# A change to a kernel

A Trainium2 kernel in Tile for eight cores. Each change is traced through the code before it is run; then its result is given, and at the end why.

## The inputs

From the reference program:

~~~python
D_MODEL = 1024
BATCH = 1
SEQ = 512
DEPTH = 1
CHUNK = 64
Q_BLOCK = 128
MEM_LEN = 256
HEAD_DIM = 64
BR_W = 512
N_BRANCH = 4
A_HEADS = BR_W // (2 * HEAD_DIM)
F_HEADS = BR_W // HEAD_DIM
CONV_W = BR_W
CONV_K = 31
SC_W = BR_W
SC_K = 3
IN_COLS = 3 * BR_W + (3 * BR_W + F_HEADS) + 2 * CONV_W + 3 * SC_W
X_HEADS = 4
X_HEAD_DIM = 128
X_W = X_HEADS * X_HEAD_DIM
D_FF = 2816
FFN_K = 3
EPS = 1e-6
kernel_name = "hybrid_parallel_gated_streaming_encoder"
_drawn_inputs = setup_float32
def setup_float32(seed: int = 0) -> dict:
    key = jax.random.key(0)
    ks = iter(jax.random.split(key, 48))
    L, D = DEPTH, D_MODEL
    def nrm(shape, scale):
        return jax.random.normal(next(ks), shape, jnp.float32) * scale
    def gain(shape):
        return 1.0 + nrm(shape, 0.05)
    return {
        "x": nrm((BATCH, SEQ, D), 1.0),
        "mem": nrm((BATCH, MEM_LEN, D), 1.0),
        "norm_mix_pre": gain((L, D)),
        "norm_mix_post": gain((L, D)),
        "w_in": nrm((L, D, IN_COLS), D ** -0.5),
        "b_fgt": 2.0 + nrm((L, F_HEADS), 0.1),
        "lam_q1": nrm((L, HEAD_DIM), 0.1),
        "lam_k1": nrm((L, HEAD_DIM), 0.1),
        "lam_q2": nrm((L, HEAD_DIM), 0.1),
        "lam_k2": nrm((L, HEAD_DIM), 0.1),
        "diff_norm": gain((L, 2 * HEAD_DIM)),
        "b_glu": nrm((L, 2 * CONV_W), 0.02),
        "conv_dw": nrm((L, CONV_K, CONV_W), CONV_K ** -0.5),
        "conv_dw_b": nrm((L, CONV_W), 0.02),
        "conv_ln_g": gain((L, CONV_W)),
        "conv_ln_b": nrm((L, CONV_W), 0.02),
        "sc_w": nrm((L, SC_K, SC_W), SC_K ** -0.5),
        "w_branch": nrm((L, N_BRANCH, BR_W, D), BR_W ** -0.5),
        "w_gate": nrm((L, D, N_BRANCH * D), D ** -0.5),
        "b_gate": nrm((L, N_BRANCH * D), 0.02),
        "w_out": nrm((L, D, D), D ** -0.5),
        "norm_x_pre": gain((L, D)),
        "norm_x_post": gain((L, D)),
        "norm_mem": gain((L, D)),
        "w_xq": nrm((L, D, X_W), D ** -0.5),
        "w_xkv": nrm((L, D, 2 * X_W), D ** -0.5),
        "w_xo": nrm((L, X_W, D), X_W ** -0.5),
        "norm_ffn_pre": gain((L, D)),
        "norm_ffn_post": gain((L, D)),
        "w_up": nrm((L, D, 2 * D_FF), D ** -0.5),
        "ffn_dw": nrm((L, FFN_K, 2 * D_FF), FFN_K ** -0.5),
        "ffn_dw_b": nrm((L, 2 * D_FF), 0.02),
        "w_down": nrm((L, D_FF, D), D_FF ** -0.5),
    }
def setup_float32(seed=0):
    import zlib
    import numpy as np
    out = dict(_drawn_inputs(seed))
    spreads = {}
    factors = {'b_fgt': 40.664,
     'lam_q1': 200.0,
     'lam_k2': 200.0,
     'b_glu': 7.569,
     'conv_dw_b': 4.499,
     'conv_ln_g': 2.99,
     'conv_ln_b': 8.0,
     'b_gate': 8.0,
     'ffn_dw_b': 4.171,
     'diff_norm': 3.879,
     'lam_k1': 8.0}
    for name, (base, spread) in spreads.items():
        noise = np.random.default_rng([zlib.crc32(name.encode()), seed]).standard_normal(out[name].shape)
        drawn = base * np.exp(spread * noise) if base else spread * noise
        out[name] = __import__('jax').numpy.asarray(drawn.astype(out[name].dtype))
    for name, factor in factors.items():
        out[name] = (out[name] * factor).astype(out[name].dtype)
    return out
def setup_inputs():
    return {k: jnp.asarray(v).astype(jnp.bfloat16) for k, v in setup_float32(0).items()}
~~~

## The kernel

This version passes the check below. Parts that the changes do not touch are left out, as marked.

~~~python
from concourse import mybir
import concourse.bass as bass
BF = mybir.dt.bfloat16
F32 = mybir.dt.float32
A = mybir.AluOpType
ACTF = mybir.ActivationFunctionType
AX = mybir.AxisListType
G = [list(range(8))]
EPS = 1e-6
SH = ("core_a", "core_b", "hbm")
def input_shard_spec():
    return {
        "w_branch": (None, None, None, SH),
        "w_xkv": (None, None, SH),
        "w_down": (None, SH, None),
        "conv_dw": (None, None, SH),
        "conv_dw_b": (None, SH),
        "conv_ln_g": (None, SH),
        "conv_ln_b": (None, SH),
        "sc_w": (None, None, SH),
    }
def kernel(tc, ins, outs):
    nc = tc.nc
    V, S, P, T, SY = nc.vector, nc.scalar, nc.gpsimd, nc.tensor, nc.sync
    out = outs[0]
    x, mem = ins["x"][0], ins["mem"][0]
    w_in, w_gate, w_up = ins["w_in"][0], ins["w_gate"][0], ins["w_up"][0]
    S.preload_act_table_set("natural_log_exp_and_others")
    spid = nc.sync.partition_id()
# ... lines 30 to 32 left out
    def after(i, j):
        tc.add_manual_dep(i.ins, j.ins.name, dep_sync, reason="pace")
    from contextlib import ExitStack
    with ExitStack() as es:
        C = es.enter_context(tc.sbuf_pool(name="c", bufs=1))
        W = es.enter_context(tc.sbuf_pool(name="w", bufs=1))
        K = es.enter_context(tc.sbuf_pool(name="k", bufs=1))
        R = es.enter_context(tc.sbuf_pool(name="r", bufs=2))
        PM = es.enter_context(tc.psum_pool(name="pm", bufs=4))
        PT = es.enter_context(tc.psum_pool(name="pt", bufs=2))
        PS = es.enter_context(tc.psum_pool(name="ps", bufs=2))
        def mm(shape=(128, 512), dt=F32):
            return PM.tile(list(shape), dt, tag="mm", name="mm")
        def tp(shape=(128, 1024), dt=BF):
            return PT.tile(list(shape), dt, tag="tp", name="tp")
        def sm(shape=(128, 512), dt=F32):
            return PS.tile(list(shape), dt, tag="sm", name="sm")
        stall = K.tile([16, 512], F32, name="stall")
        csall = K.tile([128, 8, 2, 256], BF, name="csall")
        afall = K.tile([128, 8, 512], BF, name="afall")
        xkvall = K.tile([128, 8, 256], BF, name="xkvall")
        mixT = K.tile([128, 8, 64], BF, name="mixT")
        hfall = K.tile([128, 8, 8, 64], BF, name="hfall")
        rsb = K.tile([128, 2, 4, 512], BF, name="rsb")
        finall = K.tile([128, 8, 512], BF, name="finall")
        cc = es.enter_context(tc.collective(
            replica_groups=G, sems=10,
            shared_outs=[stall[:], csall[:], afall[:], xkvall[:], mixT[:], hfall[:], rsb[:], finall[:]]))
        def send(sem, dst, src, acq, **kw):
            inc = cc.remote_dma_broadcast_einops(dst, src, remote_sem=cc.sems[sem], **kw)
            t = cc.last_trigger
            cc.wait_inc(cc.sems[sem], inc, acquire=[acq])
            return t
        xs = W.tile([128, 4, 1024], BF, name="xs", tag="w3")
        for t in range(4):
            SY.dma_start(out=xs[:, t, :], in_=x[t * 128:(t + 1) * 128, :])
        prow = C.tile([128, 128], BF, name="prow")
        crow = C.tile([48, 64], BF, name="crow")
        P.memset(prow[:], 0.0)
        S.dma_start(out=prow[0:8, :], in_=ins["norm_mix_pre"][0].rearrange("(k p) -> k p", p=128))
        S.dma_start(out=crow[0:31, :], in_=ins["conv_dw"][0])
        S.dma_start(out=crow[31:32, :], in_=ins["conv_dw_b"][:])
        S.dma_start(out=crow[32:34, :], in_=ins["b_glu"][0].rearrange("(u c) -> u c", u=2)[:, bass.ds(apid * 64, 64)])
        S.dma_start(out=crow[34:35, :], in_=ins["conv_ln_g"][:])
        S.dma_start(out=crow[35:36, :], in_=ins["conv_ln_b"][:])
        S.dma_start(out=crow[36:39, :], in_=ins["sc_w"][0])
        wqkv = W.tile([128, 8, 386], BF, name="wqkv", tag="w1")
        w_in_r = w_in.rearrange("(k p) c -> p k c", p=128)
        base = (spid // 4) * 1536 + (spid % 4) * 128
        for i in range(3):
            SY.dma_start(out=wqkv[:, :, i * 128:(i + 1) * 128], in_=w_in_r[:, :, bass.ds(base + i * 512, 128)])
        SY.dma_start(out=wqkv[:, :, 384:386], in_=w_in_r[:, :, bass.ds((spid % 4) * 2 + 3072, 2)])
        wcs = W.tile([128, 8, 5, 64], BF, name="wcs")
        for i in range(5):
            SY.dma_start(out=wcs[:, :, i, :], in_=w_in_r[:, :, bass.ds(spid * 64 + (3080 + i * 512), 64)])
        P.dma_start(out=prow[8:16, :], in_=ins["norm_mem"][0].rearrange("(k p) -> k p", p=128))
        P.dma_start(out=prow[16:24, :], in_=ins["norm_x_pre"][0].rearrange("(k p) -> k p", p=128))
        P.dma_start(out=prow[24:32, :], in_=ins["norm_ffn_pre"][0].rearrange("(k p) -> k p", p=128))
        SY.dma_start(out=prow[32:36, :], in_=ins["b_gate"][0].rearrange("(n c) -> n c", n=4)[:, bass.ds(spid * 128, 128)])
        P.dma_start(out=prow[36:37, :], in_=ins["diff_norm"][:])
        lamt = C.tile([1, 4, 64], BF, name="lamt")
        for i, n in enumerate(("lam_q1", "lam_k1", "lam_q2", "lam_k2")):
            P.dma_start(out=lamt[:, i, :], in_=ins[n][:])
        wg = W.tile([128, 8, 4, 128], BF, name="wg", tag="w2")
        wg_r = w_gate.rearrange("(k p) c -> p k c", p=128)
        wgl = []
        for n in range(4):
            wgl.append(SY.dma_start(out=wg[:, :, n, :], in_=wg_r[:, :, bass.ds(spid * 128 + n * 1024, 128)]))
        wb = W.tile([128, 2, 4, 128], BF, name="wb")
        wbcs = W.tile([128, 8, 128], BF, name="wbcs")
        wbr = ins["w_branch"][0]
        for n in range(2):
            SY.dma_start(out=wb[:, n, :, :], in_=wbr[n].rearrange("(k p) c -> p k c", p=128))
        for n in range(2):
            SY.dma_start(out=wbcs[n * 64:(n + 1) * 64, :, :], in_=wbr[2 + n].rearrange("(k p) c -> p k c", p=64))
        FR = 40
        bup = ins["ffn_dw"][0]
        bub = ins["ffn_dw_b"][0]
        for gv in range(2):
            for kt in range(3):
                w = 128 if kt < 2 else 96
                SY.dma_start(out=prow[FR + gv * 9 + kt * 3: FR + gv * 9 + kt * 3 + 3, 0:w],
                             in_=bup[:, bass.ds(spid * 352 + (gv * 2816 + kt * 128), w)])
                SY.dma_start(out=prow[FR + 18 + gv * 3 + kt: FR + 19 + gv * 3 + kt, 0:w],
                             in_=bub.unsqueeze(0)[:, bass.ds(spid * 352 + (gv * 2816 + kt * 128), w)])
        ident = C.tile([128, 128], BF, name="ident")
        P.memset(ident[:], 1.0)
        P.affine_select(out=ident[:], in_=ident[:], pattern=[[-1, 128]], compare_op=A.is_equal, fill=0.0, base=0, channel_multiplier=1)
        identf = C.tile([128, 128], F32, name="identf")
        V.tensor_copy(identf[:], ident[:])
        tri = C.tile([128, 512], BF, name="tri")
        P.memset(tri[:], 1.0)
        P.affine_select(out=tri[:, 0:128], in_=tri[:, 0:128], pattern=[[1, 128]], compare_op=A.is_ge, fill=0.0, base=0, channel_multiplier=-1)
        mask2 = C.tile([128, 2, 128], BF, name="mask2")
        P.memset(mask2[:], 0.0)
        P.memset(mask2[0:64, 0, 64:128], -1e30)
        P.affine_select(out=mask2[:, 1, :], in_=mask2[:, 1, :], pattern=[[-1, 128]], compare_op=A.is_ge, fill=-1e30, base=0, channel_multiplier=1)
        vgrp = vpid // 4
        mask = C.tile([128, 128], BF, name="mask")
        V.tensor_copy(mask[:].unsqueeze(1), mask2[:, bass.ds(vgrp, 1), :])
        vm2 = C.tile([128, 2, 2, 128], BF, name="vm2")
# ... lines 134 to 136 left out
        vm = C.tile([128, 2, 128], BF, name="vm")
        V.tensor_copy(vm[:].unsqueeze(1), vm2[:, bass.ds(vgrp, 1), :, :])
        ftab = C.tile([128, 2], F32, name="ftab")
        P.memset(ftab[:, 0:1], 0.0)
        P.memset(ftab[:, 1:2], 1.0)
        isF = C.tile([128, 1], F32, name="isF")
        V.tensor_copy(isF[:], ftab[:, bass.ds(vgrp, 1)])
        isA = C.tile([128, 1], F32, name="isA")
        V.tensor_scalar(isA[:], isF[:], -1.0, 1.0, A.mult, A.add)
        mhalf = C.tile([128, 256], F32, name="mhalf")
        P.memset(mhalf[:], -0.5)
        epsc = C.tile([128, 1], F32, name="epsc")
        P.memset(epsc[:], EPS)
        onef = C.tile([1, 128], F32, name="onef")
        P.memset(onef[:], 1.0)
        blk2 = C.tile([128, 2], BF, name="blk2")
        P.memset(blk2[:], 0.0)
        P.memset(blk2[0:64, 0:1], 1.0)
        P.memset(blk2[64:128, 1:2], 1.0)
        l16s = C.tile([16, 2], F32, name="l16s")
        V.tensor_reduce(l16s[:], identf[0:16, 0:16].rearrange("p (r h) -> p h r", h=2), AX.X, A.add)
        l16 = C.tile([16, 2, 64], F32, name="l16")
        V.tensor_scalar(l16[:], l16s[:].unsqueeze(2).to_broadcast([16, 2, 64]), 1.0 / 512, None, A.mult)
        pairs = C.tile([128, 64], F32, name="pairs")
        V.tensor_tensor(pairs[:], identf[:, 0:64], identf[:, 64:128], A.add)
        pair = C.tile([128, 2, 64], F32, name="pair")
        V.tensor_scalar(pair[:], pairs[:].unsqueeze(1).to_broadcast([128, 2, 64]), 1.0 / 1024, None, A.mult)
        s16 = C.tile([128, 16], F32, name="s16")
        V.tensor_reduce(s16[:], identf[:].rearrange("p (r j) -> p j r", j=16), AX.X, A.add)
        sel = C.tile([128, 4, 64], BF, name="sel")
        P.memset(sel[:], 0.0)
        for m in range(4):
            V.tensor_copy(sel[:, m, m * 16:(m + 1) * 16], s16[:])
        pp1 = tp([128, 128])
        T.transpose(pp1[:, 0:8], prow[0:8, :], ident[0:8, 0:8])
        gmix = C.tile([128, 8], F32, name="gmix")
        V.tensor_copy(gmix[:], pp1[:, 0:8])
        ccp = tp([128, 128])
        T.transpose(ccp[0:64, 0:39], crow[0:39, :], ident[0:39, 0:39])
        T.transpose(ccp[64:128, 0:39], crow[0:39, :], ident[0:39, 0:39], tile_position=(0, 64))
        ccol = C.tile([128, 39], F32, name="ccol")
        V.tensor_copy(ccol[:], ccp[:, 0:39])
        chalf = C.tile([128, 39], F32, name="chalf")
        V.tensor_scalar(chalf[:], ccol[:], 0.5, None, A.mult)
        cwb = C.tile([128, 31], BF, name="cwb")
        V.tensor_scalar(cwb[:], ccp[:, 0:31], 0.5, None, A.mult)
        diag = C.tile([128, 31, 128], BF, name="diag")
        P.tensor_tensor(diag[:, 0:16, :], ident[:].unsqueeze(1).to_broadcast([128, 16, 128]),
                        cwb[:, 0:16].unsqueeze(2).to_broadcast([128, 16, 128]), A.mult)
        V.tensor_tensor(diag[:, 16:31, :], ident[:].unsqueeze(1).to_broadcast([128, 15, 128]),
                        cwb[:, 16:31].unsqueeze(2).to_broadcast([128, 15, 128]), A.mult)
        ss = C.tile([128, 4], F32, name="ss")
        rs = C.tile([128, 4], F32, name="rs")
        hT = W.tile([128, 8, 512], BF, name="hT", tag="w4")
        xn = K.tile([128, 4, 1024], BF, name="xn", tag="b1")
        for t in range(4):
            sqj = R.tile([128, 1024], BF, name="sqj", tag="st%d" % (t % 2))
            if t % 2 == 0:
                S.activation(sqj[:], xs[:, t, :], ACTF.Square, accum_out=ss[:, t:t + 1])
            else:
                V.tensor_tensor_reduce(sqj[:], xs[:, t, :], xs[:, t, :], 1.0, 0.0, A.mult, A.add, ss[:, t:t + 1])
# ... lines 198 to 207 left out
        qT = K.tile([128, 512], BF, name="qT")
        kT = K.tile([128, 512], BF, name="kT")
# ... lines 210 to 217 left out
        v0 = K.tile([128, 4, 128], BF, name="v0")
        v1 = K.tile([128, 4, 128], BF, name="v1")
        fg = K.tile([128, 4, 2], F32, name="fg")
        for b2 in range(2):
            ps = mm([128, 2, 130])
            for bb in range(2):
                b = b2 * 2 + bb
                for k in range(8):
                    T.matmul(ps[:, bb, :], lhsT=hT[:, k, b * 128:(b + 1) * 128], rhs=wqkv[:, k, 256:386], start=(k == 0), stop=(k == 7))
            V.tensor_copy(fg[:, b2 * 2:b2 * 2 + 2, :], ps[:, :, 128:130])
            V.tensor_tensor(v0[:, b2 * 2:b2 * 2 + 2, :], ps[:, :, 0:128], vm[:, 0:1, :].to_broadcast([128, 2, 128]), A.mult)
            V.tensor_tensor(v1[:, b2 * 2:b2 * 2 + 2, :], ps[:, :, 0:128], vm[:, 1:2, :].to_broadcast([128, 2, 128]), A.mult)
        bft = C.tile([128, 2], BF, name="bft")
        SY.dma_start(out=bft[:], in_=ins["b_fgt"][:, bass.ds((spid % 4) * 2, 2)].to_broadcast([128, 2]))
        f1 = C.tile([128, 4, 2], F32, name="f1")
        V.tensor_tensor(f1[:], fg[:], bft[:].unsqueeze(1).to_broadcast([128, 4, 2]), A.add)
        fa = C.tile([128, 4, 2], F32, name="fa")
        V.scalar_tensor_tensor(fa[:], f1[:], -1.0, f1[:], A.mult, A.max)
        fe = C.tile([128, 4, 2], F32, name="fe")
        S.activation(fe[:], fa[:], ACTF.Exp, scale=-1.0)
        fl = C.tile([128, 4, 2], F32, name="fl")
        lnop = S.activation(fl[:], fe[:], ACTF.Ln, bias=1.0)
# ... lines 240 to 242 left out
        fhl = C.tile([128, 2, 4, 2], BF, name="fhl")
# ... lines 244 to 246 left out
        cb = K.tile([128, 2, 512], F32, name="cb", tag="cb")
# ... lines 248 to 259 left out
        lp = C.tile([1, 2, 64], F32, name="lp")
        V.tensor_tensor(lp[:], lamt[:].rearrange("p (a b) c -> p a b c", b=2)[:, :, 0, :],
                        lamt[:].rearrange("p (a b) c -> p a b c", b=2)[:, :, 1, :], A.mult)
        lsum = C.tile([1, 2], F32, name="lsum")
        V.tensor_reduce(lsum[:], lp[:], AX.X, A.add)
        lex = C.tile([1, 2], F32, name="lex")
        S.activation(lex[:], lsum[:], ACTF.Exp)
        nlam = C.tile([1, 1], F32, name="nlam")
# ... lines 268 to 271 left out
        coeft = C.tile([128, 2], F32, name="coeft")
        P.memset(coeft[:], 1.0)
        V.tensor_copy(coeft[:, 0:1], lps[:])
        coef = C.tile([128, 1], F32, name="coef")
# ... lines 276 to 278 left out
        pcol = C.tile([128, 64], F32, name="pcol")
        V.tensor_copy(pcol[:], pp2[:, 0:64])
        bgh = C.tile([128, 4], F32, name="bgh")
        V.tensor_scalar(bgh[:], pcol[:, 32:36], 0.5, None, A.mult)
        geff = C.tile([128, 1], F32, name="geff")
        V.tensor_scalar(geff[:], pcol[:, 36:37], 0.8, None, A.mult)
        V.tensor_scalar(geff[:], geff[:], isA[:], isF[:], A.mult, A.add)
        u2 = K.tile([128, 286], BF, name="u2")
        psg = mm([128, 2, 256])
        for i in range(2):
            for k in range(8):
                for th in range(2):
                    T.matmul(psg[th * 64:(th + 1) * 64, i, :], lhsT=wcs[:, k, i, :], rhs=hT[:, k, th * 256:(th + 1) * 256],
                             start=(k == 0), stop=(k == 7), tile_position=(0, th * 64))
        glu = K.tile([128, 256], BF, name="glu")
        gl = S.activation(glu[:], psg[:, 1, :], ACTF.Tanh, bias=chalf[:, 33:34], scale=0.5)
        after(gl, lnop)
        V.tensor_scalar(glu[:], glu[:], 1.0, None, A.add)
        P.memset(u2[0:64, 0:30], 0.0)
        V.scalar_tensor_tensor(u2[:, 30:286], psg[:, 0, :], ccol[:, 32:33], glu[:], A.add, A.mult)
        V.tensor_copy(u2[64:128, 0:30], u2[0:64, 256:286])
        yT = tp([128, 4, 128])
        pT = {}
        for i in range(4):
            L = 128 * (i + 1)
            sc = [mm(), mm()]
            for c in range(2):
                T.matmul(sc[c][:, 0:L], lhsT=qT[c * 64:(c + 1) * 64, i * 128:(i + 1) * 128], rhs=kT[c * 64:(c + 1) * 64, 0:L],
# ... lines 307 to 309 left out
            rsum = R.tile([128, 2], F32, name="rsum")
            nmx = R.tile([128, 2], F32, name="nmx")
            pe = R.tile([128, 2, 512], BF, name="pe")
            av = sm([128, 2, 128])
            for c in range(2):
                st = R.tile([128, 512], F32, name="st%d" % c)
                V.tensor_tensor_reduce(st[:, 0:L], sc[c][:, 0:L], cb[:, c, 0:L], -0.125, 3e38, A.add, A.min, nmx[:, c:c + 1])
                S.activation(pe[:, c, 0:L], st[:, 0:L], ACTF.Exp, bias=nmx[:, c:c + 1], scale=-1.0, accum_out=rsum[:, c:c + 1])
            for c in range(2):
# ... lines 319 to 321 left out
                pts = R.tile([128, 4, 128], BF, name="pts%d" % c)
# ... lines 323 to 331 left out
            ya = R.tile([128, 128], F32, name="ya")
            V.tensor_scalar(ya[:], av[:, 0, :], rsum[:, 0:1], None, A.mult)
            V.scalar_tensor_tensor(ya[:], av[:, 1, :], rsum[:, 1:2], ya[:], A.mult, A.add)
            ysq = R.tile([128, 128], F32, name="ysq")
            yss = R.tile([128, 1], F32, name="yss")
# ... lines 337 to 339 left out
            yb = R.tile([128, 128], BF, name="yb")
            V.tensor_scalar(yb[:], ya[:], yss[:], None, A.mult)
            pT[i] = yb
            yt = tp([128, 128])
            T.transpose(yt[:], yb[:], ident[:])
            if i == 0:
                afT = K.tile([128, 512], BF, name="afT")
            S.activation(afT[:, i * 128:(i + 1) * 128], yt[:], ACTF.Copy, scale=geff[:])
        pc = mm([128, 256])
        for k in range(31):
            T.matmul(pc[:], lhsT=diag[:, k, :], rhs=u2[:, k:k + 256], start=(k == 0), stop=(k == 30))
        yc = K.tile([128, 2, 256], BF, name="yc")
        V.tensor_scalar(yc[:, 0, :], pc[:], ccol[:, 31:32], None, A.add)
        V.tensor_tensor(yc[:, 1, :], yc[:, 0, :], yc[:, 0, :], A.mult)
        pst = sm([2, 512])
        T.matmul(pst[:], lhsT=blk2[:], rhs=yc[:].rearrange("p a t -> p (a t)"), start=True, stop=True)
        stm = K.tile([2, 512], F32, name="stm")
        V.tensor_copy(stm[:], pst[:])
        send(0, stall[:], stm[:], stall[:], repeat="R p f -> S (R p) f")
        psx = mm([128, 2, 256])
        psc = mm([128, 256])
        for i, dst in ((2, psx[:, 0, :]), (3, psx[:, 1, :]), (4, psc[:])):
            for k in range(8):
                for th in range(2):
                    T.matmul(dst[th * 64:(th + 1) * 64, :], lhsT=wcs[:, k, i, :], rhs=hT[:, k, th * 256:(th + 1) * 256],
                             start=(k == 0), stop=(k == 7), tile_position=(0, th * 64))
        sxb = K.tile([128, 2, 256], BF, name="sxb")
        S.copy(sxb[:], psx[:])
        w2 = K.tile([128, 258], BF, name="w2")
# ... lines 369 to 371 left out
        yS = K.tile([128, 256], BF, name="yS")
# ... lines 373 to 377 left out
        t_af = send(2, afall[:], afT[:], afall[:], repeat="R p f -> S p R f")
        gate = K.tile([128, 4, 512], BF, name="gate")
        for n in range(4):
            ps = mm()
            for k in range(8):
                T.matmul(ps[:], lhsT=wg[:, k, n, :], rhs=hT[:, k, :], start=(k == 0), stop=(k == 7))
            S.activation(gate[:, n, :], ps[:], ACTF.Tanh, bias=bgh[:, n:n + 1], scale=0.5)
            V.tensor_scalar(gate[:, n, :], gate[:, n, :], 0.5, 0.5, A.mult, A.add)
        psl = sm([128, 2, 256])
        T.matmul(psl[:].rearrange("p a t -> p (a t)"), lhsT=l16[:].rearrange("p a c -> p (a c)"), rhs=stall[:], start=True, stop=True)
        m2 = K.tile([128, 256], F32, name="m2")
        S.activation(m2[:], psl[:, 0, :], ACTF.Square)
        var = K.tile([128, 256], F32, name="var")
        V.tensor_tensor(var[:], psl[:, 1, :], m2[:], A.subtract)
        V.tensor_scalar(var[:], var[:], 0.0, EPS, A.max, A.add)
        P.tensor_tensor(var[:], var[:], mhalf[:], A.pow)
        dd = K.tile([128, 256], F32, name="dd")
        V.tensor_tensor(dd[:], yc[:, 0, :], psl[:, 0, :], A.subtract)
        V.tensor_tensor(dd[:], dd[:], var[:], A.mult)
        V.tensor_scalar(dd[:], dd[:], chalf[:, 34:35], chalf[:, 35:36], A.mult, A.add)
        tc_ = K.tile([128, 256], BF, name="tc_")
        S.activation(tc_[:], dd[:], ACTF.Tanh)
        yC = K.tile([128, 256], BF, name="yC")
        V.scalar_tensor_tensor(yC[:], tc_[:], 1.0, dd[:], A.add, A.mult)
        send(3, csall[0:64], yC[:], csall[0:64], repeat="R (h c) t -> S c R h t", sizes={"h": 2})
        ms = K.tile([128, 2, 1024], BF, name="ms", tag="cb")
        ld = SY.dma_start(out=ms[:], in_=mem.rearrange("(t p) d -> p t d", p=128))
        wxkv = W.tile([128, 8, 128], BF, name="wxkv")
        SY.dma_start(out=wxkv[:], in_=ins["w_xkv"][0].rearrange("(k p) c -> p k c", p=128))
        wo = W.tile([128, 8, 1024], BF, name="wo")
        wo_r = ins["w_out"][0].rearrange("(k p) c -> p k c", p=128)
        for k in range(4):
            ld = SY.dma_start(out=wo[:, 2 * k:2 * k + 2, :], in_=wo_r[:, 2 * k:2 * k + 2, :])
        xo_ = K.tile([128, 512], BF, name="xo_")
        for h in range(2):
            SY.dma_start(out=xo_[h * 64:(h + 1) * 64, :], in_=x[bass.ds(spid * 64, 64), h * 512:(h + 1) * 512])
        gb = {}
        for n in ("norm_mix_post", "norm_x_post", "norm_ffn_post"):
            gb[n] = C.tile([128, 512], BF, name="g_" + n)
            for h in range(2):
                SY.dma_start(out=gb[n][h * 64:(h + 1) * 64, :], in_=ins[n][:, h * 512:(h + 1) * 512].to_broadcast([64, 512]))
        late = []
        wxq = W.tile([128, 8, 512], BF, name="wxq", tag="w2")
        late.append(SY.dma_start(out=wxq[:], in_=ins["w_xq"][0].rearrange("(k p) c -> p k c", p=128)))
        wxo = W.tile([128, 4, 1024], BF, name="wxo", tag="w3")
        late.append(SY.dma_start(out=wxo[:], in_=ins["w_xo"][0].rearrange("(k p) c -> p k c", p=128)))
        wu = W.tile([128, 8, 2, 352], BF, name="wu", tag="w4")
        wu_r = w_up.rearrange("(k p) c -> p k c", p=128)
        for gv in range(2):
            late.append(SY.dma_start(out=wu[:, :, gv, :], in_=wu_r[:, :, bass.ds(spid * 352 + gv * 2816, 352)]))
        wd = W.tile([128, 3, 1024], BF, name="wd", tag="w1")
        wdn = ins["w_down"][0]
        late.append(SY.dma_start(out=wd[:, 0:2, :], in_=wdn[0:256].rearrange("(k p) c -> p k c", p=128)))
        late.append(SY.dma_start(out=wd[0:96, 2, :], in_=wdn[256:352]))
        mss = C.tile([128, 2], F32, name="mss")
        mT = K.tile([128, 8, 256], BF, name="mT")
        for t in range(2):
            sqj = R.tile([128, 1024], BF, name="sqj", tag="st%d" % (t % 2))
            S.activation(sqj[:], ms[:, t, :], ACTF.Square, accum_out=mss[:, t:t + 1])
            V.tensor_scalar(mss[:, t:t + 1], mss[:, t:t + 1], 1.0 / 1024, EPS, A.mult, A.add)
            P.tensor_tensor(mss[:, t:t + 1], mss[:, t:t + 1], mhalf[:, 0:1], A.pow)
            P.tensor_scalar(ms[:, t, :], ms[:, t, :], mss[:, t:t + 1], None, A.mult)
            pt = tp([128, 8, 128])
# ... lines 441 to 446 left out
        xkvm = K.tile([128, 256], BF, name="xkvm")
        S.copy(xkvm[:], px[:])
        send(4, xkvall[:], xkvm[:], xkvall[:], repeat="R p f -> S p R f")
        mix = K.tile([128, 512], BF, name="mix")
# ... lines 451 to 456 left out
        for n in range(2):
            pr = R.tile([128, 512], BF, name="prc%d" % n, tag="pe")
# ... lines 459 to 461 left out
        for n in range(2):
            ps = mm()
            for k in range(4):
                T.matmul(ps[:], lhsT=wb[:, n, k, :], rhs=afall[:, n * 4 + k, :], start=(k == 0), stop=(k == 3))
            pr = R.tile([128, 512], BF, name="pra%d" % n, tag="pts0")
            V.tensor_tensor(pr[:], gate[:, n, :], ps[:], A.mult)
            V.tensor_tensor((prods[0] if n == 0 else mix)[:], prods[0][:], pr[:], A.add)
        t_mix = send(5, mixT[:], mix[:], mixT[:], rearrange="R p (S t) -> S p R t")
        after(late[0], t_af)
        xv = K.tile([128, 2, 512], BF, name="xv")
        for mb in range(2):
            pt = tp([128, 4, 128])
            for h in range(4):
                T.transpose(pt[:, h, :], xkvall[:, 4 + h, mb * 128:(mb + 1) * 128], ident[:])
            S.copy(xv[:, mb, :], pt[:].rearrange("p h c -> p (h c)"))
        def norm_stats(src, nm):
            sq = R.tile([128, 512], BF, name="nsq", tag="pts1")
            s1 = C.tile([128, 1], F32, name="ns1" + nm)
            S.activation(sq[:], src, ACTF.Square, accum_out=s1[:])
            p1 = sm([128, 1])
            T.matmul(p1[:], lhsT=pair[:].rearrange("p a c -> p (a c)"), rhs=s1[:], start=True, stop=True)
            r1 = C.tile([128, 1], F32, name="nr1" + nm)
            V.tensor_scalar(r1[:], p1[:], EPS, None, A.add)
            P.tensor_tensor(r1[:], r1[:], mhalf[:, 0:1], A.pow)
            return r1
        def post_norm(py, g, res, dst, nm):
            yg = K.tile([128, 512], F32, name="yg" + nm, tag="yg")
            r1 = norm_stats(py[:], nm)
            V.tensor_tensor(yg[:], py[:], g[:], A.mult)
            V.scalar_tensor_tensor(dst[:], yg[:], r1[:], res[:], A.mult, A.add)
        def pre_norm_T(xt, c0, nm):
            r2 = norm_stats(xt[:], nm)
            hx = K.tile([128, 512], BF, name="hx" + nm)
            V.tensor_scalar(hx[:], xt[:], r2[:], None, A.mult)
            pt = tp([128, 4, 2, 64])
            for j in range(4):
                T.transpose(pt[:, j].rearrange("p h t -> p (h t)"), hx[:, j * 128:(j + 1) * 128], ident[:])
            hxT = K.tile([128, 2, 4, 64], BF, name="hxT" + nm)
            V.tensor_tensor(hxT[:].rearrange("p h j t -> p j h t"), pt[:],
                            pcol[:, c0:c0 + 8].rearrange("p (h j) -> p j h", h=2).unsqueeze(3).to_broadcast([128, 4, 2, 64]), A.mult)
            return hxT
        py = mm()
# ... lines 504 to 507 left out
        x1 = K.tile([128, 512], F32, name="x1")
# ... lines 509 to 514 left out
        xq = K.tile([128, 4, 64], BF, name="xq")
# ... lines 516 to 521 left out
        xnm = C.tile([128, 2], F32, name="xnm")
        V.tensor_reduce(xnm[:], psx2[:], AX.X, A.max, negate=True)
        xp = K.tile([128, 2, 256], BF, name="xp")
        xsum = C.tile([128, 2], F32, name="xsum")
# ... lines 526 to 533 left out
        xpT = K.tile([128, 2, 2, 128], BF, name="xpT")
# ... lines 535 to 540 left out
        oxT = K.tile([128, 4, 64], BF, name="oxT")
# ... lines 542 to 547 left out
        x2 = K.tile([128, 512], F32, name="x2")
# ... lines 549 to 551 left out
        act = K.tile([128, 3, 512], BF, name="act")
        for kt in range(3):
            w = 128 if kt < 2 else 96
            uu = []
            for gv in range(2):
# ... lines 557 to 562 left out
                z = R.tile([128, 514], BF, name="z%d" % gv, tag="st%d" % gv)
                u = R.tile([128, 512], BF, name="u%d" % gv, tag=("pe", "pts0")[gv])
# ... lines 565 to 570 left out
            sg = R.tile([128, 512], BF, name="sg", tag="pts1")
# ... lines 572 to 575 left out
        dn = K.tile([128, 2, 4, 512], BF, name="dn", tag="b1")
# ... lines 577 to 592 left out
        fin = K.tile([128, 512], BF, name="fin")
# ... lines 594 to 598 left out
~~~

## The check

Each version is built for the chip and then run in the instruction-level simulator with its race detector on. The run must end, and the outputs must be finite and agree with the reference within bounds. A version can fail by a data race, a semaphore race, a deadlock, NaN or inf, wrong values, a read of memory that it has not written, or a refusal by the build. The simulator fills memory that was never written with NaN and refuses most reads of bytes that still belong to an earlier tile. Tile gives a tile its slot at its first write; tiles of one tag take their slots in the order in which the code first writes them, while other ready work may be reordered; a deadlock over slots is found when the kernel is built.

## Change 1, to the kernel above

~~~diff
--- before.py
+++ after.py
@@ -47,7 +47,7 @@
             return PT.tile(list(shape), dt, tag="tp", name="tp")
         def sm(shape=(128, 512), dt=F32):
             return PS.tile(list(shape), dt, tag="sm", name="sm")
-        stall = K.tile([16, 512], F32, name="stall")
+        stall = K.tile([128, 8, 8], F32, name="stall")
         csall = K.tile([128, 8, 2, 256], BF, name="csall")
         afall = K.tile([128, 8, 512], BF, name="afall")
         xkvall = K.tile([128, 8, 256], BF, name="xkvall")
@@ -67,9 +67,10 @@
         for t in range(4):
             SY.dma_start(out=xs[:, t, :], in_=x[t * 128:(t + 1) * 128, :])
         prow = C.tile([128, 128], BF, name="prow")
+        V.memset(prow[:], 0.0)
         crow = C.tile([48, 64], BF, name="crow")
-        P.memset(prow[:], 0.0)
-        S.dma_start(out=prow[0:8, :], in_=ins["norm_mix_pre"][0].rearrange("(k p) -> k p", p=128))
+        prow1 = C.tile([8, 128], BF, name="prow1")
+        S.dma_start(out=prow1[:], in_=ins["norm_mix_pre"][0].rearrange("(k p) -> k p", p=128))
         S.dma_start(out=crow[0:31, :], in_=ins["conv_dw"][0])
         S.dma_start(out=crow[31:32, :], in_=ins["conv_dw_b"][:])
         S.dma_start(out=crow[32:34, :], in_=ins["b_glu"][0].rearrange("(u c) -> u c", u=2)[:, bass.ds(apid * 64, 64)])
@@ -79,32 +80,35 @@
         wqkv = W.tile([128, 8, 386], BF, name="wqkv", tag="w1")
         w_in_r = w_in.rearrange("(k p) c -> p k c", p=128)
         base = (spid // 4) * 1536 + (spid % 4) * 128
-        for i in range(3):
+        for i in (2, 0, 1):
             SY.dma_start(out=wqkv[:, :, i * 128:(i + 1) * 128], in_=w_in_r[:, :, bass.ds(base + i * 512, 128)])
-        SY.dma_start(out=wqkv[:, :, 384:386], in_=w_in_r[:, :, bass.ds((spid % 4) * 2 + 3072, 2)])
+            if i == 2:
+                SY.dma_start(out=wqkv[:, :, 384:386], in_=w_in_r[:, :, bass.ds((spid % 4) * 2 + 3072, 2)])
+        bft = C.tile([128, 2], BF, name="bft")
+        SY.dma_start(out=bft[:], in_=ins["b_fgt"][:, bass.ds((spid % 4) * 2, 2)].to_broadcast([128, 2]))
         wcs = W.tile([128, 8, 5, 64], BF, name="wcs")
-        for i in range(5):
+        def load_cs(i):
             SY.dma_start(out=wcs[:, :, i, :], in_=w_in_r[:, :, bass.ds(spid * 64 + (3080 + i * 512), 64)])
-        P.dma_start(out=prow[8:16, :], in_=ins["norm_mem"][0].rearrange("(k p) -> k p", p=128))
-        P.dma_start(out=prow[16:24, :], in_=ins["norm_x_pre"][0].rearrange("(k p) -> k p", p=128))
-        P.dma_start(out=prow[24:32, :], in_=ins["norm_ffn_pre"][0].rearrange("(k p) -> k p", p=128))
-        SY.dma_start(out=prow[32:36, :], in_=ins["b_gate"][0].rearrange("(n c) -> n c", n=4)[:, bass.ds(spid * 128, 128)])
-        P.dma_start(out=prow[36:37, :], in_=ins["diff_norm"][:])
+        load_cs(0)
+        load_cs(1)
         lamt = C.tile([1, 4, 64], BF, name="lamt")
         for i, n in enumerate(("lam_q1", "lam_k1", "lam_q2", "lam_k2")):
-            P.dma_start(out=lamt[:, i, :], in_=ins[n][:])
+            SY.dma_start(out=lamt[:, i, :], in_=ins[n][:])
+        SY.dma_start(out=prow[36:37, :], in_=ins["diff_norm"][:])
+        SY.dma_start(out=prow[32:36, :], in_=ins["b_gate"][0].rearrange("(n c) -> n c", n=4)[:, bass.ds(spid * 128, 128)])
+        for i in range(2, 5):
+            load_cs(i)
+        SY.dma_start(out=prow[8:16, :], in_=ins["norm_mem"][0].rearrange("(k p) -> k p", p=128))
+        SY.dma_start(out=prow[16:24, :], in_=ins["norm_x_pre"][0].rearrange("(k p) -> k p", p=128))
+        SY.dma_start(out=prow[24:32, :], in_=ins["norm_ffn_pre"][0].rearrange("(k p) -> k p", p=128))
         wg = W.tile([128, 8, 4, 128], BF, name="wg", tag="w2")
         wg_r = w_gate.rearrange("(k p) c -> p k c", p=128)
-        wgl = []
+        pace = []
         for n in range(4):
-            wgl.append(SY.dma_start(out=wg[:, :, n, :], in_=wg_r[:, :, bass.ds(spid * 128 + n * 1024, 128)]))
+            pace.append(SY.dma_start(out=wg[:, :, n, :], in_=wg_r[:, :, bass.ds(spid * 128 + n * 1024, 128)]))
         wb = W.tile([128, 2, 4, 128], BF, name="wb")
         wbcs = W.tile([128, 8, 128], BF, name="wbcs")
         wbr = ins["w_branch"][0]
-        for n in range(2):
-            SY.dma_start(out=wb[:, n, :, :], in_=wbr[n].rearrange("(k p) c -> p k c", p=128))
-        for n in range(2):
-            SY.dma_start(out=wbcs[n * 64:(n + 1) * 64, :, :], in_=wbr[2 + n].rearrange("(k p) c -> p k c", p=64))
         FR = 40
         bup = ins["ffn_dw"][0]
         bub = ins["ffn_dw_b"][0]
@@ -115,6 +119,8 @@
                              in_=bup[:, bass.ds(spid * 352 + (gv * 2816 + kt * 128), w)])
                 SY.dma_start(out=prow[FR + 18 + gv * 3 + kt: FR + 19 + gv * 3 + kt, 0:w],
                              in_=bub.unsqueeze(0)[:, bass.ds(spid * 352 + (gv * 2816 + kt * 128), w)])
+        mhalf = C.tile([128, 4], F32, name="mhalf")
+        P.memset(mhalf[:], -0.5)
         ident = C.tile([128, 128], BF, name="ident")
         P.memset(ident[:], 1.0)
         P.affine_select(out=ident[:], in_=ident[:], pattern=[[-1, 128]], compare_op=A.is_equal, fill=0.0, base=0, channel_multiplier=1)
@@ -143,20 +149,10 @@
         V.tensor_copy(isF[:], ftab[:, bass.ds(vgrp, 1)])
         isA = C.tile([128, 1], F32, name="isA")
         V.tensor_scalar(isA[:], isF[:], -1.0, 1.0, A.mult, A.add)
-        mhalf = C.tile([128, 256], F32, name="mhalf")
-        P.memset(mhalf[:], -0.5)
         epsc = C.tile([128, 1], F32, name="epsc")
         P.memset(epsc[:], EPS)
         onef = C.tile([1, 128], F32, name="onef")
         P.memset(onef[:], 1.0)
-        blk2 = C.tile([128, 2], BF, name="blk2")
-        P.memset(blk2[:], 0.0)
-        P.memset(blk2[0:64, 0:1], 1.0)
-        P.memset(blk2[64:128, 1:2], 1.0)
-        l16s = C.tile([16, 2], F32, name="l16s")
-        V.tensor_reduce(l16s[:], identf[0:16, 0:16].rearrange("p (r h) -> p h r", h=2), AX.X, A.add)
-        l16 = C.tile([16, 2, 64], F32, name="l16")
-        V.tensor_scalar(l16[:], l16s[:].unsqueeze(2).to_broadcast([16, 2, 64]), 1.0 / 512, None, A.mult)
         pairs = C.tile([128, 64], F32, name="pairs")
         V.tensor_tensor(pairs[:], identf[:, 0:64], identf[:, 64:128], A.add)
         pair = C.tile([128, 2, 64], F32, name="pair")
@@ -168,23 +164,9 @@
         for m in range(4):
             V.tensor_copy(sel[:, m, m * 16:(m + 1) * 16], s16[:])
         pp1 = tp([128, 128])
-        T.transpose(pp1[:, 0:8], prow[0:8, :], ident[0:8, 0:8])
+        T.transpose(pp1[:, 0:8], prow1[:], ident[0:8, 0:8])
         gmix = C.tile([128, 8], F32, name="gmix")
         V.tensor_copy(gmix[:], pp1[:, 0:8])
-        ccp = tp([128, 128])
-        T.transpose(ccp[0:64, 0:39], crow[0:39, :], ident[0:39, 0:39])
-        T.transpose(ccp[64:128, 0:39], crow[0:39, :], ident[0:39, 0:39], tile_position=(0, 64))
-        ccol = C.tile([128, 39], F32, name="ccol")
-        V.tensor_copy(ccol[:], ccp[:, 0:39])
-        chalf = C.tile([128, 39], F32, name="chalf")
-        V.tensor_scalar(chalf[:], ccol[:], 0.5, None, A.mult)
-        cwb = C.tile([128, 31], BF, name="cwb")
-        V.tensor_scalar(cwb[:], ccp[:, 0:31], 0.5, None, A.mult)
-        diag = C.tile([128, 31, 128], BF, name="diag")
-        P.tensor_tensor(diag[:, 0:16, :], ident[:].unsqueeze(1).to_broadcast([128, 16, 128]),
-                        cwb[:, 0:16].unsqueeze(2).to_broadcast([128, 16, 128]), A.mult)
-        V.tensor_tensor(diag[:, 16:31, :], ident[:].unsqueeze(1).to_broadcast([128, 15, 128]),
-                        cwb[:, 16:31].unsqueeze(2).to_broadcast([128, 15, 128]), A.mult)
         ss = C.tile([128, 4], F32, name="ss")
         rs = C.tile([128, 4], F32, name="rs")
         hT = W.tile([128, 8, 512], BF, name="hT", tag="w4")
@@ -227,8 +209,6 @@
             V.tensor_copy(fg[:, b2 * 2:b2 * 2 + 2, :], ps[:, :, 128:130])
             V.tensor_tensor(v0[:, b2 * 2:b2 * 2 + 2, :], ps[:, :, 0:128], vm[:, 0:1, :].to_broadcast([128, 2, 128]), A.mult)
             V.tensor_tensor(v1[:, b2 * 2:b2 * 2 + 2, :], ps[:, :, 0:128], vm[:, 1:2, :].to_broadcast([128, 2, 128]), A.mult)
-        bft = C.tile([128, 2], BF, name="bft")
-        SY.dma_start(out=bft[:], in_=ins["b_fgt"][:, bass.ds((spid % 4) * 2, 2)].to_broadcast([128, 2]))
         f1 = C.tile([128, 4, 2], F32, name="f1")
         V.tensor_tensor(f1[:], fg[:], bft[:].unsqueeze(1).to_broadcast([128, 4, 2]), A.add)
         fa = C.tile([128, 4, 2], F32, name="fa")
@@ -283,7 +263,24 @@
         geff = C.tile([128, 1], F32, name="geff")
         V.tensor_scalar(geff[:], pcol[:, 36:37], 0.8, None, A.mult)
         V.tensor_scalar(geff[:], geff[:], isA[:], isF[:], A.mult, A.add)
-        u2 = K.tile([128, 286], BF, name="u2")
+        ccp = tp([128, 128])
+        T.transpose(ccp[0:64, 0:39], crow[0:39, :], ident[0:39, 0:39])
+        T.transpose(ccp[64:128, 0:39], crow[0:39, :], ident[0:39, 0:39], tile_position=(0, 64))
+        ccol = C.tile([128, 39], F32, name="ccol")
+        V.tensor_copy(ccol[:], ccp[:, 0:39])
+        chalf = C.tile([128, 39], F32, name="chalf")
+        V.tensor_scalar(chalf[:], ccol[:], 0.5, None, A.mult)
+        cw = C.tile([128, 16], BF, name="cw")
+        P.memset(cw[64:128, 15:16], 0.0)
+        V.tensor_copy(cw[0:64, :], chalf[0:64, 0:31:2])
+        V.tensor_copy(cw[64:128, 0:15], chalf[64:128, 1:30:2])
+        id2 = C.tile([128, 64], BF, name="id2")
+        V.tensor_copy(id2[:], pairs[:])
+        dw2 = C.tile([128, 16, 64], BF, name="dw2")
+        V.tensor_tensor(dw2[:], id2[:].unsqueeze(1).to_broadcast([128, 16, 64]), cw[:].unsqueeze(2).to_broadcast([128, 16, 64]), A.mult)
+        cbias = C.tile([128, 1], F32, name="cbias")
+        P.memset(cbias[64:128, :], 0.0)
+        V.tensor_copy(cbias[0:64, :], ccol[0:64, 31:32])
         psg = mm([128, 2, 256])
         for i in range(2):
             for k in range(8):
@@ -294,9 +291,32 @@
         gl = S.activation(glu[:], psg[:, 1, :], ACTF.Tanh, bias=chalf[:, 33:34], scale=0.5)
         after(gl, lnop)
         V.tensor_scalar(glu[:], glu[:], 1.0, None, A.add)
+        u2 = K.tile([128, 542], BF, name="u2")
         P.memset(u2[0:64, 0:30], 0.0)
-        V.scalar_tensor_tensor(u2[:, 30:286], psg[:, 0, :], ccol[:, 32:33], glu[:], A.add, A.mult)
-        V.tensor_copy(u2[64:128, 0:30], u2[0:64, 256:286])
+        P.memset(u2[64:128, 0:29], 0.0)
+        P.memset(u2[64:128, 541:542], 0.0)
+        V.scalar_tensor_tensor(u2[0:64, 30:286], psg[0:64, 0, :], ccol[0:64, 32:33], glu[0:64, :], A.add, A.mult)
+        V.scalar_tensor_tensor(u2[64:128, 285:541], psg[64:128, 0, :], ccol[64:128, 32:33], glu[64:128, :], A.add, A.mult)
+        V.tensor_copy(u2[64:128, 29:285], u2[0:64, 30:286])
+        V.tensor_copy(u2[0:64, 286:542], u2[64:128, 285:541])
+        pc = mm()
+        for m in range(16):
+            a = m % 2
+            T.matmul(pc[a * 64:(a + 1) * 64, :], lhsT=dw2[:, m, :], rhs=u2[:, 2 * m:2 * m + 512],
+                     start=(m < 2), stop=(m >= 14), tile_position=(0, a * 64))
+        ycT = K.tile([128, 512], BF, name="ycT")
+        S.activation(ycT[:], pc[:], ACTF.Identity, bias=cbias[:])
+        pyc = sm([128, 4, 64])
+        for b in range(4):
+            T.matmul(pyc[:, b, :], lhsT=ycT[:, b * 128:(b + 1) * 128], rhs=id2[:], start=True, stop=True)
+        yv = K.tile([128, 4, 64], F32, name="yv")
+        V.tensor_copy(yv[:], pyc[:])
+        ysqc = K.tile([128, 4, 64], F32, name="ysqc")
+        S.activation(ysqc[:], pyc[:], ACTF.Square)
+        stm = C.tile([128, 2, 4], F32, name="stm")
+        V.tensor_reduce(stm[:, 0, :], yv[:], AX.X, A.add)
+        V.tensor_reduce(stm[:, 1, :], ysqc[:], AX.X, A.add)
+        send(0, stall[:], stm[:].rearrange("p a b -> p (a b)"), stall[:], repeat="R p f -> S p R f")
         yT = tp([128, 4, 128])
         pT = {}
         for i in range(4):
@@ -345,17 +365,6 @@
             if i == 0:
                 afT = K.tile([128, 512], BF, name="afT")
             S.activation(afT[:, i * 128:(i + 1) * 128], yt[:], ACTF.Copy, scale=geff[:])
-        pc = mm([128, 256])
-        for k in range(31):
-            T.matmul(pc[:], lhsT=diag[:, k, :], rhs=u2[:, k:k + 256], start=(k == 0), stop=(k == 30))
-        yc = K.tile([128, 2, 256], BF, name="yc")
-        V.tensor_scalar(yc[:, 0, :], pc[:], ccol[:, 31:32], None, A.add)
-        V.tensor_tensor(yc[:, 1, :], yc[:, 0, :], yc[:, 0, :], A.mult)
-        pst = sm([2, 512])
-        T.matmul(pst[:], lhsT=blk2[:], rhs=yc[:].rearrange("p a t -> p (a t)"), start=True, stop=True)
-        stm = K.tile([2, 512], F32, name="stm")
-        V.tensor_copy(stm[:], pst[:])
-        send(0, stall[:], stm[:], stall[:], repeat="R p f -> S (R p) f")
         psx = mm([128, 2, 256])
         psc = mm([128, 256])
         for i, dst in ((2, psx[:, 0, :]), (3, psx[:, 1, :]), (4, psc[:])):
@@ -383,31 +392,40 @@
                 T.matmul(ps[:], lhsT=wg[:, k, n, :], rhs=hT[:, k, :], start=(k == 0), stop=(k == 7))
             S.activation(gate[:, n, :], ps[:], ACTF.Tanh, bias=bgh[:, n:n + 1], scale=0.5)
             V.tensor_scalar(gate[:, n, :], gate[:, n, :], 0.5, 0.5, A.mult, A.add)
-        psl = sm([128, 2, 256])
-        T.matmul(psl[:].rearrange("p a t -> p (a t)"), lhsT=l16[:].rearrange("p a c -> p (a c)"), rhs=stall[:], start=True, stop=True)
-        m2 = K.tile([128, 256], F32, name="m2")
-        S.activation(m2[:], psl[:, 0, :], ACTF.Square)
-        var = K.tile([128, 256], F32, name="var")
-        V.tensor_tensor(var[:], psl[:, 1, :], m2[:], A.subtract)
+        stt = C.tile([128, 2, 4], F32, name="stt")
+        V.tensor_reduce(stt[:].rearrange("p a b -> p (a b)"), stall[:].rearrange("p r s -> p s r"), AX.X, A.add)
+        V.tensor_scalar(stt[:], stt[:], 1.0 / 512, None, A.mult)
+        var = C.tile([128, 4], F32, name="var")
+        V.tensor_tensor(var[:], stt[:, 0], stt[:, 0], A.mult)
+        V.tensor_tensor(var[:], stt[:, 1], var[:], A.subtract)
         V.tensor_scalar(var[:], var[:], 0.0, EPS, A.max, A.add)
         P.tensor_tensor(var[:], var[:], mhalf[:], A.pow)
-        dd = K.tile([128, 256], F32, name="dd")
-        V.tensor_tensor(dd[:], yc[:, 0, :], psl[:, 0, :], A.subtract)
-        V.tensor_tensor(dd[:], dd[:], var[:], A.mult)
-        V.tensor_scalar(dd[:], dd[:], chalf[:, 34:35], chalf[:, 35:36], A.mult, A.add)
+        yn = K.tile([128, 4, 64], BF, name="yn")
+        for b in range(4):
+            V.tensor_scalar(yn[:, b, :], yv[:, b, :], stt[:, 0, b:b + 1], var[:, b:b + 1], A.subtract, A.mult)
+        pyn = tp([128, 2, 128])
+        for b in range(4):
+            h = b // 2
+            T.transpose(pyn[h * 64:(h + 1) * 64, b % 2, :], yn[:, b, :], ident[:], tile_position=(0, h * 64))
+        dd = K.tile([128, 256], BF, name="dd")
+        V.tensor_scalar(dd[:], pyn[:].rearrange("p a t -> p (a t)"), chalf[:, 34:35], chalf[:, 35:36], A.mult, A.add)
         tc_ = K.tile([128, 256], BF, name="tc_")
         S.activation(tc_[:], dd[:], ACTF.Tanh)
         yC = K.tile([128, 256], BF, name="yC")
         V.scalar_tensor_tensor(yC[:], tc_[:], 1.0, dd[:], A.add, A.mult)
         send(3, csall[0:64], yC[:], csall[0:64], repeat="R (h c) t -> S c R h t", sizes={"h": 2})
+        for n in range(2):
+            pace.append(SY.dma_start(out=wb[:, n, :, :], in_=wbr[n].rearrange("(k p) c -> p k c", p=128)))
+        for n in range(2):
+            pace.append(SY.dma_start(out=wbcs[n * 64:(n + 1) * 64, :, :], in_=wbr[2 + n].rearrange("(k p) c -> p k c", p=64)))
         ms = K.tile([128, 2, 1024], BF, name="ms", tag="cb")
-        ld = SY.dma_start(out=ms[:], in_=mem.rearrange("(t p) d -> p t d", p=128))
+        pace.append(SY.dma_start(out=ms[:], in_=mem.rearrange("(t p) d -> p t d", p=128)))
         wxkv = W.tile([128, 8, 128], BF, name="wxkv")
-        SY.dma_start(out=wxkv[:], in_=ins["w_xkv"][0].rearrange("(k p) c -> p k c", p=128))
+        pace.append(SY.dma_start(out=wxkv[:], in_=ins["w_xkv"][0].rearrange("(k p) c -> p k c", p=128)))
         wo = W.tile([128, 8, 1024], BF, name="wo")
         wo_r = ins["w_out"][0].rearrange("(k p) c -> p k c", p=128)
         for k in range(4):
-            ld = SY.dma_start(out=wo[:, 2 * k:2 * k + 2, :], in_=wo_r[:, 2 * k:2 * k + 2, :])
+            pace.append(SY.dma_start(out=wo[:, 2 * k:2 * k + 2, :], in_=wo_r[:, 2 * k:2 * k + 2, :]))
         xo_ = K.tile([128, 512], BF, name="xo_")
         for h in range(2):
             SY.dma_start(out=xo_[h * 64:(h + 1) * 64, :], in_=x[bass.ds(spid * 64, 64), h * 512:(h + 1) * 512])
@@ -416,19 +434,25 @@
             gb[n] = C.tile([128, 512], BF, name="g_" + n)
             for h in range(2):
                 SY.dma_start(out=gb[n][h * 64:(h + 1) * 64, :], in_=ins[n][:, h * 512:(h + 1) * 512].to_broadcast([64, 512]))
-        late = []
         wxq = W.tile([128, 8, 512], BF, name="wxq", tag="w2")
-        late.append(SY.dma_start(out=wxq[:], in_=ins["w_xq"][0].rearrange("(k p) c -> p k c", p=128)))
+        wxq_r = ins["w_xq"][0].rearrange("(k p) c -> p k c", p=128)
+        for k in range(2):
+            pace.append(SY.dma_start(out=wxq[:, 4 * k:4 * k + 4], in_=wxq_r[:, 4 * k:4 * k + 4]))
         wxo = W.tile([128, 4, 1024], BF, name="wxo", tag="w3")
-        late.append(SY.dma_start(out=wxo[:], in_=ins["w_xo"][0].rearrange("(k p) c -> p k c", p=128)))
+        wxo_r = ins["w_xo"][0].rearrange("(k p) c -> p k c", p=128)
+        for k in range(2):
+            pace.append(SY.dma_start(out=wxo[:, 2 * k:2 * k + 2], in_=wxo_r[:, 2 * k:2 * k + 2]))
         wu = W.tile([128, 8, 2, 352], BF, name="wu", tag="w4")
         wu_r = w_up.rearrange("(k p) c -> p k c", p=128)
         for gv in range(2):
-            late.append(SY.dma_start(out=wu[:, :, gv, :], in_=wu_r[:, :, bass.ds(spid * 352 + gv * 2816, 352)]))
+            for k in range(2):
+                pace.append(SY.dma_start(out=wu[:, 4 * k:4 * k + 4, gv, :], in_=wu_r[:, 4 * k:4 * k + 4, bass.ds(spid * 352 + gv * 2816, 352)]))
         wd = W.tile([128, 3, 1024], BF, name="wd", tag="w1")
         wdn = ins["w_down"][0]
-        late.append(SY.dma_start(out=wd[:, 0:2, :], in_=wdn[0:256].rearrange("(k p) c -> p k c", p=128)))
-        late.append(SY.dma_start(out=wd[0:96, 2, :], in_=wdn[256:352]))
+        pace.append(SY.dma_start(out=wd[:, 0:2, :], in_=wdn[0:256].rearrange("(k p) c -> p k c", p=128)))
+        pace.append(SY.dma_start(out=wd[0:96, 2, :], in_=wdn[256:352]))
+        for a, b in zip(pace, pace[2:]):
+            after(b, a)
         mss = C.tile([128, 2], F32, name="mss")
         mT = K.tile([128, 8, 256], BF, name="mT")
         for t in range(2):
@@ -467,7 +491,6 @@
             V.tensor_tensor(pr[:], gate[:, n, :], ps[:], A.mult)
             V.tensor_tensor((prods[0] if n == 0 else mix)[:], prods[0][:], pr[:], A.add)
         t_mix = send(5, mixT[:], mix[:], mixT[:], rearrange="R p (S t) -> S p R t")
-        after(late[0], t_af)
         xv = K.tile([128, 2, 512], BF, name="xv")
         for mb in range(2):
             pt = tp([128, 4, 128])
~~~

### Trace

1. Hunks in order.
   - `stall` goes from [16,512] F32 to [128,8,8] F32.
   - The `prow` memset moves to VectorE, and `norm_mix_pre` goes to a new tile `prow1` [8,128].
   - The SY loads are reordered. `bft` moves up, `lamt` and prow rows 8:32 and 36 move from P to SY, and `wcs` loads through `load_cs`.
   - `wgl` becomes `pace`. The `wb`/`wbcs` loads move below send(3).
   - `mhalf` shrinks to [128,4] and moves up. `blk2`, `l16s`, `l16`, `cwb` and `diag` go.
   - `ccp`/`ccol`/`chalf` move below `geff`. New tiles: `cw`, `id2`, `dw2`, `cbias`.
   - `u2` becomes [128,542]. The convolution becomes 16 matmuls, followed by `ycT`, `pyc` (tag sm), `yv`, `ysqc`, a new `stm`, and send 0 before attention.
   - The old convolution and send are removed.
   - The layer norm is rewritten with `stt`, `var`, `yn`, `pyn` (tag tp) and a BF `dd`.
   - Late weight loads are split and chained by `after(b, a)`. `after(late[0], t_af)` goes.

2. prow. `V.memset(prow[:], 0.0)` precedes every prow DMA in program order, and Tile tracks that overlap. Are rows left unwritten for the transpose into `pp2`? Rows 0:8 and 37:40 hold zeros from the memset. Rows 8:32, 32:36 and 36 are loaded. FR = 40, with taps 40..57 and biases 58..63. `pcol` columns 0:8 become zero, and the printed consumers use 32:36, 36:37 and `c0:c0+8`. The `c0` values are in omitted calls. `gmix` is taken from `prow1[:]`, shape [8,128], with an 8×8 identity, giving pp1[:,0:8]. No NaN arises here.

3. SY loads. `for i in (2, 0, 1)` still fills columns 0:384, and 384:386 is loaded when i == 2. `load_cs` runs for 0, 1, then 2, 3, 4, so all five slices are filled. `bft` is written under the same name before `f1`. The four `lamt` rows are still loaded. Every byte keeps a writer.

4. mhalf. Printed uses are `mhalf[:, 0:1]` and now `mhalf[:]` with a [128,4] `var`; both fit. Omitted lines may use mhalf or the removed names `wgl`, `blk2`, `l16`, `diag`; they cannot be judged. No printed surviving line names a removed tile.

5. Convolution weights. `chalf[0:64, 0:31:2]` selects 0,2,…,30: 16 elements into `cw[0:64, :]`. `chalf[64:128, 1:30:2]` selects 1,3,…,29: 15 elements into `cw[64:128, 0:15]`. Column 15 of the upper half is zeroed by `P.memset(cw[64:128, 15:16], 0.0)`. So cw is complete. A stepped slice is a plain free-dimension step on VectorE. `pairs[p,j]` is 1 where p mod 64 = j, so `dw2[p,m,c]` is a diagonal holding half taps 2m (lower) and 2m+1 (upper). The half pairs with `glu` = tanh + 1, as before. `cbias` has both halves written.

6. u2. Lower half: zeros at 0:30, tokens 0..255 at 30:286, tokens 256..511 copied to 286:542. Upper half: zeros at 0:29, tokens 0..255 copied to 29:285, tokens 256..511 at 285:541, zero at 541. Thus lo[j] is token j−30 and hi[j] is token j−29. Is any column read unwritten? At m = 15 the window is `u2[:, 30:542]`, last column 541, which both halves wrote. The copies read `u2[0:64, 30:286]` and `u2[64:128, 285:541]`, each written by the preceding `scalar_tensor_tensor`. Widths are 256 on both sides. Those are RAW dependencies inside one tile, which Tile tracks.

7. Taps. Output t needs sum over k of w[k]·token(t+k−30). For m = 0, lo[t] is tap 0 and hi[t] is token t−29, tap 1. For m = 7, lo[t+14] and hi[t+14] are taps 14 and 15. For m = 15, lo[t+30] is tap 30 and hi has weight 0. All 31 taps appear once.

8. PSUM accumulation. Even m writes `pc[0:64]`, odd m writes `pc[64:128]`, with `start=(m < 2)`. Does m = 1's start destroy m = 0's sum? The Trainium skill page on PSUM says a first matmul clears the whole bank only on the quadrants written. m = 0 covers partitions 0–63 and m = 1 covers 64–127, so the groups stay apart. Stops come at m = 14 and 15. These are column tiles over the full row range, so the row-tile collision does not apply. Output is 512 fp32, exactly one bank.

9. Merge. `ycT` is the BF copy with the bias on the lower half only. `pyc[:, b, :]` = ycT block transposed times `id2`, which adds partitions c and c+64, joining even and odd partial sums. Four single-shot `start=True` matmuls use disjoint columns of one bank. A later start clears bits, not data, and none of them accumulates afterwards, so all four slices survive. `yv` on V and `ysqc` on S both read that bank; Tile serializes same-bank accesses by two engines. Identity is a filler function present in every table set by the ScalarE page, so the preloaded set serves it.

10. Statistics. `stm[:, 0, :]` and `[:, 1, :]` are reduced from [128,4,64] into [128,4] F32, so all eight columns are written. send(0) puts [128,8] at `stall[:, R, :]`, which matches the shape pattern of `afall`. Ranks R = 0..7 fill all 64 values. `wait_inc` acquires `stall` on the same sem 0, and the only reader, `stt`, follows in program order. Could the earlier wait cycle? stm depends on hT, wcs, crow and local work, not on any printed receive, so each core can send without a peer's later send.

11. Norm. `stall` rearranged "p r s -> p s r" is reduced to 8 values and divided by 512 = 8×64 channels. `var` is E[y²] − mean², clamped, plus EPS, to the power −0.5. `P.tensor_tensor` touches only SBUF here. Scalars `stt[:, 0, b:b + 1]` and `var[:, b:b + 1]` are [128,1] F32. Token = b·128 + p on both `yv` and the statistics, so they agree.

12. Back-transpose. `yn[:, b, :]` [128,64] with `ident[:]` gives [64,128] in `pyn[h*64:…, b%2, :]`. b = 0,1 land at h = 0, columns 0:128 and 128:256; b = 3 lands at h = 1, columns 128:256, token 384. This is the old (half, channel) × 256 layout that send(3) splits. BF in gives BF out, even unit-step runs. All of pyn is written before `dd`. Rounding yn and dd to BF is a small relative error beside the bf16 result `yC`.

13. Pool slots. `ccp` is copied out at once to `ccol`, so its tp slot frees; `pc` and `pyc` have local readers before attention needs their slots. `pyn` waits for stall, which step 10 shows arrives independently of later tp tiles. `yT` has no printed write, and omitted lines hold any other use. No cycle is visible. Space falls: `diag` alone freed 7936 bytes per partition, against 2048 for dw2 and about 1 KiB each for yv, ysqc and ycT.

14. Pacing. `after(gl, lnop)` makes the first argument wait on the second, so `after(b, a)` makes each load wait for the load two earlier in `pace`. List order equals program order. Slot waits: ms on the `cb` readers, wxq on the gate matmuls reading wg, wxo on xs, wu on hT, wd on wqkv. Does any of those readers need a load queued behind it? Attention, gates, psx and the convolution use wg, wqkv, wcs and hT, all loaded or computed earlier; wb and wbcs are queued ahead of ms and have no slot predecessor. The chain runs forward. Dropping `after(late[0], t_af)` removes only pacing, since wxq's slot still waits for the wg readers.

15. Weighing. No fault was established. The riskiest new access is the last convolution window `u2[:, 30:542]`, closed by `P.memset(u2[64:128, 541:542], 0.0)` and the copy into `u2[0:64, 286:542]`. Remaining doubt lies in omitted uses of removed or narrowed tiles and the small F32 remote broadcast. The forecast is a pass.

Verdict before the run: it passes the check (chance of passing: 84 in 100).

### Result

The version passed the check.

## Why change 1 passed

A near version produced NaN or inf:

~~~text
concourse.bass_interp.WorkerFailure: Worker process crashed during simulation: 1 (exit code 1), 2 (exit code 1), 3 (exit code 1), 4 (exit code 1), 5 (exit code 1), 6 (exit code 1), 7 (exit code 1), 8 (exit code 1)
Worker 1 raised bass_rust.NonfiniteError: tp_434 has 1664 nan elements, 20.3125%
(The other workers' errors are in this exception's `raised`, and on stderr.)
~~~

From that version to this one:

~~~diff
--- before.py
+++ after.py
@@ -68,4 +68,5 @@
             SY.dma_start(out=xs[:, t, :], in_=x[t * 128:(t + 1) * 128, :])
         prow = C.tile([128, 128], BF, name="prow")
+        V.memset(prow[:], 0.0)
         crow = C.tile([48, 64], BF, name="crow")
         prow1 = C.tile([8, 128], BF, name="prow1")
~~~

The easiest place to break is `prow`, whose loads do not cover it. Nothing loads rows 0:8 now that `norm_mix_pre` goes to `prow1`, and nothing loads rows 37:40. The six tap rows and two bias rows of `kt` = 2 get only columns 0:96, because `w` is 96. Within rows 0:64 that leaves 11 × 128 + 8 × 32 = 1664 elements; rows 64:128 are never loaded either.

The near version lacks only `V.memset(prow[:], 0.0)`, and its message counts 1664 NaN elements, 20.3125%, in a `tp` tile. That percentage implies 8192 elements, which fits 64 rows of `prow` transposed into a 128 × 64 slice of a tile. The transpose itself is left out, but `V.tensor_copy(pcol[:], pp2[:, 0:64])` makes `pp2` the likely tile.

The rule comes from the check: memory never written is NaN. In this version the memset writes the whole tile before any `prow` load, and Tile orders those overlapping writes. The kernel before the change had `P.memset(prow[:], 0.0)`, also ahead of its `prow` loads. The run settles the simulator result; a chip run is not run.

The trace in hindsight. Step 2 decided the point that the near version exposes: it closed on the memset of the whole tile and named rows 0:8 and 37:40, which are 1408 of the 1664 elements. It did not mention the other 256, columns 96:128 of eight rows, which the same line covers. Step 15 named the `u2` window as the riskiest access instead; that window is fully written. Steps 2, 4 and 13 left omitted uses open, of the `c0` arguments, removed names and `yT`; the pass settles those for this check, along with the F32 broadcast of step 15.

To carry over. When a change redirects a load out of a packed staging tile, or moves its memset, count the rows and the partial columns that no load covers, and check that a memset of the whole tile still precedes the loads and the transpose.
